# A change to a kernel

A Trainium2 kernel in raw Bass. Each change is traced through the code before it is run; then its result is given, and at the end why.

## The inputs

From the reference program:

~~~python
D_MODEL = 1024
BATCH = 1
SEQ = 128
DEPTH = 1
DEC_BATCH = 1
DEC_SEQ = 512
PAST_LEN = 128
GRID_W = 64
POS_BASE = 10000.0
N_DIR = 2
CONV_W = 4
LN_EPS = 1e-5
RMS_EPS = 1e-6
H_A = 4
DK_A = 128
DV_A = 128
QK_A = H_A * DK_A
W_A = H_A * DV_A
QKV_A = 2 * QK_A + W_A
CHUNK_A = 64
W_B = 512
NB_B = 4
BW_B = W_B // NB_B
LRU_C = 8.0
H_C = 4
DK_C = 128
DV_C = 128
QK_C = H_C * DK_C
W_C = H_C * DV_C
CHUNK_C = 64
N_GROUPS = 4
E_PER_GROUP = 8
N_EXPERTS = N_GROUPS * E_PER_GROUP
TOP_K = 2
D_EXPERT = 256
DN_ALPHA = (2 * DEPTH) ** 0.25
DN_BETA = (8 * DEPTH) ** -0.25
IN_SIZES = (QKV_A, W_B, W_A, N_DIR * H_A, N_DIR * H_A, W_B, QK_C, QK_C, W_C, W_C, N_DIR * H_C, N_DIR * H_C, 3 * D_MODEL)
N_IN = sum(IN_SIZES)
kernel_name = 'hybrid_bidir_deltanet_rglru_mlstm_hmoe_step'
~~~

The reference program's inputs, by name, type and shape:

~~~text
x_prompt: float32 [1, 128, 1024]
x_sample: float32 [1, 512, 1024]
state_delta: float32 [1, 1, 2, 4, 128, 128]
state_lru: float32 [1, 1, 2, 512]
state_mlstm_C: float32 [1, 1, 2, 4, 128, 128]
state_mlstm_n: float32 [1, 1, 2, 4, 128]
state_mlstm_m: float32 [1, 1, 2, 4]
c: float32 [1, 1024]
c_ctx: float32 [1024]
w_mod: float32 [1, 1024, 6144]
b_mod: float32 [1, 6144]
w_in: float32 [1, 1024, 8224]
conv_a: float32 [1, 4, 1536]
delta_a_log: float32 [1, 2, 4]
delta_dt_bias: float32 [1, 2, 4]
delta_norm: float32 [1, 128]
conv_b_w: float32 [1, 4, 512]
conv_b_b: float32 [1, 512]
lru_wa: float32 [1, 2, 4, 128, 128]
lru_ba: float32 [1, 2, 512]
lru_wx: float32 [1, 2, 4, 128, 128]
lru_bx: float32 [1, 2, 512]
lru_lambda: float32 [1, 2, 512]
mlstm_bi: float32 [1, 2, 4]
mlstm_bf: float32 [1, 2, 4]
mlstm_norm: float32 [1, 512]
w_pa: float32 [1, 512, 1024]
w_pb: float32 [1, 512, 1024]
w_pc: float32 [1, 512, 1024]
w_out: float32 [1, 1024, 1024]
ln1_g: float32 [1, 1024]
ln1_b: float32 [1, 1024]
ln2_g: float32 [1, 1024]
ln2_b: float32 [1, 1024]
w_rg: float32 [1, 1024, 4]
b_rg: float32 [1, 4]
w_re: float32 [1, 1024, 32]
b_re: float32 [1, 32]
w_e1: float32 [1, 32, 1024, 256]
w_e3: float32 [1, 32, 1024, 256]
w_e2: float32 [1, 32, 256, 1024]
~~~

## The kernel

This version passes the check below. Parts that the changes do not touch are left out, as marked.

~~~python
import math
import concourse.bass as bass
from concourse import mybir
F32 = mybir.dt.float32
I32 = mybir.dt.int32
ALU = mybir.AluOpType
ACT = mybir.ActivationFunctionType
AX = mybir.AxisListType.X
P = 128
D = 1024
KD = D // P
T_CTX, T_LAT = 128, 512
T = T_CTX + T_LAT
NT = T // P
H = 4
HD = 128
# ... lines 17 to 19 left out
NE = NG * EPG
DE = 256
# ... lines 22 to 25 left out
C_ID, C_TRI, C_ONE, C_NEG, C_SU, C_IOTA, C_COL = 0, 128, 384, 512, 768, 896, 1536
SPREAD = (lambda r: r, lambda r: r ^ 8, lambda r: 15 - r, lambda r: (7 - r) % 16)
ROW_AT = [16 * (p // 16) + SPREAD[p // 32](p % 16) for p in range(128)]
C_TOK1, C_TOKP = C_COL + 8, C_COL + 16
C_SEL = C_COL + 24
N_CONST = C_COL + 32
# ... lines 32 to 46 left out
class Steps:
    def __init__(self, nc, name, labels):
        self.sem = nc.alloc_semaphore(name)
        self.at = {x: n + 1 for n, x in enumerate(labels)}
        self.n, self.count = 0, len(labels)
        assert len(self.at) == len(labels), name
    def step(self, *label):
        self.n += 1
        assert self.at[label] == self.n, (label, self.at[label], self.n)
        return self.sem
    def after(self, *label):
        return self.at[label]
class LoopSteps(Steps):
    def credit(self, e):
        e.sem_inc(self.sem, self.count)
    def turn(self):
        self.n = 0
    def after(self, *label, turn):
        return (turn + 1) * self.count + self.at[label]
def program(nc, A, O, stop=99):
    cursor = [0]
    def sb(name, shape, dt=F32):
        n = 4
        for s in shape[1:]:
            n *= s
        off = cursor[0]
        cursor[0] = off + (n + 31) // 32 * 32
        assert cursor[0] <= 229344, (name, cursor[0])
        return nc.alloc_sbuf_tensor_at(name, list(shape), dt, offset=off)
    cursor[0] = (nc.sbuf_base + 63) // 64 * 64
    bank = [nc.alloc_psum_tensor(f"bank{i}", [P, 512], F32) for i in range(8)]
    def bc(ap, *shape):
        return ap.to_broadcast(list(shape))
    def heads(ap, n=HD):
        return ap.rearrange("p (h i) -> p h i", h=H)
    cst = sb("cst", [P, N_CONST])
# ... lines 83 to 97 left out
    ones = cst[:, C_ONE:C_ONE + P]
# ... lines 99 to 155 left out
    with nc.Block("ln1", no_gpsimd_drain=True) as block:
        @block.sync
        def _(sp):
            sp.dma_start(cond_in[:], A["cond"]).then_inc(got_cst, 16)
            sp.dma_start(vec[:], A["vecs"]).then_inc(got_cst, 16)
            sp.dma_start(cst[:, 0:P], A["consts"][:, 0:P]).then_inc(got_cst, 16)
            sp.dma_start(cst[:, C_COL:], A["consts"][:, C_COL:]).then_inc(got_cst, 16)
            for t in range(NT):
                sp.dma_start(x_sb[:, t, :], A["xs"][(t - 1) * P:t * P, :] if t else A["xp"]).then_inc(got_x[t], 16)
                if t == 0:
                    sp.dma_start(pos_c[:], A["pos"][0:P, D // 2:]).then_inc(got_pos, 16)
                    sp.dma_start(pos_r[:], A["pos"][:, 0:D // 2].rearrange("(t p) d -> p t d", p=P)).then_inc(got_pos, 16)
# ... lines 168 to 175 left out
            sp.dma_start(cst[:, P:C_COL], A["consts"][:, P:C_COL]).then_inc(got_lev, 16)
# ... lines 177 to 201 left out
        def _(dve):
# ... lines 203 to 207 left out
            for t in range(NT):
# ... lines 209 to 218 left out
                dve.wait_ge(vs.sem, vs.after("stat1", t))
# ... lines 220 to 366 left out
    with nc.Block("proj1", no_gpsimd_drain=True) as block:
# ... lines 368 to 542 left out
        def _(dve):
# ... lines 544 to 557 left out
            dve.tensor_tensor(spx[:, 0:40].rearrange("p (t s) -> p t s", s=8), smg[:, :, 8:16],
                              bc(row[:, R_DT:R_DT + 8].unsqueeze(1), P, NT, 8), ALU.add).then_inc(v1.step("sm", 1), 1)
            dve.tensor_tensor(spx[:, 40:80].rearrange("p (t s) -> p t s", s=8), smg[:, :, 24:32],
                              bc(row[:, R_BF:R_BF + 8].unsqueeze(1), P, NT, 8), ALU.add).then_inc(v1.step("sm", 2), 1)
            dve.tensor_tensor(smg[:, :, 16:24], smg[:, :, 16:24],
                              bc(row[:, R_BI:R_BI + 8].unsqueeze(1), P, NT, 8), ALU.add).then_inc(v1.step("sm", 3), 1)
# ... lines 564 to 570 left out
            dve.scalar_tensor_tensor(smg[:, :, 8:16], spx[:, 0:40].rearrange("p (t s) -> p t s", s=8), -1.0,
                                     bc(ea[:].unsqueeze(1), P, NT, 8), ALU.mult, ALU.mult).then_inc(v1.step("sm", 7), 1)
# ... lines 573 to 608 left out
            def unit(u):
# ... lines 610 to 677 left out
    def two(name, w=H * HD):
# ... lines 679 to 746 left out
    def both(*names):
# ... lines 748 to 775 left out
    for g in range(NT):
        more = g + 1 < NT
# ... lines 778 to 800 left out
    with nc.Block("delta", no_gpsimd_drain=True) as block:
# ... lines 802 to 874 left out
        def _(pe):
# ... lines 876 to 917 left out
            pe.matmul(bank[7][:, 120:160], ones, smg[:, :, 24:32], start=True, stop=True).then_inc(p3.step("gcs"), 1)
# ... lines 919 to 1034 left out
            for g in range(NT):
                more = g + 1 < NT
# ... lines 1037 to 1091 left out
            def square_sum(t):
# ... lines 1093 to 1098 left out
                pe.matmul(r_bank(n % 2)[:, :], ones, osq[:, t, :], start=True, stop=True).then_inc(p3.step("rms", t), 1)
# ... lines 1100 to 1115 left out
        def _(act):
# ... lines 1117 to 1213 left out
            for g in range(NT):
                more = g + 1 < NT
# ... lines 1216 to 1269 left out
        def _(dve):
# ... lines 1271 to 1276 left out
            for d in range(2):
                dve.tensor_tensor(aa[:, d, :, :], smg[:, :, 16 + 4 * d:20 + 4 * d], fc[:, 20 * d:20 * d + 20].rearrange("p (t h) -> p t h", h=H),
                                  ALU.subtract).then_inc(v3.step("a", d), 1)
            for d in range(2):
                dve.tensor_tensor(gx[:, 120 + 20 * d:140 + 20 * d].rearrange("p (t h) -> p t h", h=H),
                                  gx[:, 80:120].rearrange("p (t e) -> p t e", e=8)[:, :, 4 * d:4 * d + 4],
                                  gx[:, 40 + 20 * d:60 + 20 * d].rearrange("p (t h) -> p t h", h=H), ALU.subtract).then_inc(v3.step("diff", d), 1)
# ... lines 1284 to 1378 left out
            for g in range(NT):
                more = g + 1 < NT
# ... lines 1381 to 1522 left out
    def wide(d):
# ... lines 1524 to 1528 left out
    with nc.Block("mlstm", no_gpsimd_drain=True) as block:
# ... lines 1530 to 1635 left out
        def _(pe):
            def hd(t, h):
                return t[:, P * h:P * h + P]
            def gate(i):
# ... lines 1640 to 1647 left out
                mm.then_inc(p7.step("gate", i), 1)
# ... lines 1649 to 1714 left out
            def seven(x, p, banks, first_of, n):
                w, s_p = w_p[p % 2], w_s[p % 2]
                b = PAIRS[p][0]
                src, sums = (hT, hx) if x == "g" else (branch_y[b], yx[b - 1])
# ... lines 1719 to 1755 left out
            G_PAIR, Q_PAIR = ((bank[5], bank[4], bank[0]), 0, 4), ((bank[6], bank[7], bank[1]), 4, 2)
            ahead = None
            turns = [(1, "g", 3, 0), (1, "g", 4, 1), (1, "g", 6, 2), (1, "q", 6, 3), (2, "g", 1, 4)]
            for p in range(NPAIR):
                for x, (banks, first_of, n) in (("g", G_PAIR), ("q", Q_PAIR)):
# ... lines 1761 to 1766 left out
                    for i, _ in enumerate(products, 1 if x == "g" and p else 0):
                        if x == "q" and i == 4 and p + 1 < NPAIR:
                            ahead = seven("g", p + 1, *G_PAIR)
# ... lines 1770 to 1774 left out
        def _(act):
            def squash(i):
                act.wait_ge(p7.sem, p7.after("gate", i))
# ... lines 1778 to 1833 left out
        def _(dve):
# ... lines 1835 to 1854 left out
            def operand_sum(x, m):
# ... lines 1856 to 1858 left out
                if m == 1:
                    dve.wait_ge(p7.sem, p7.after("proj" if x else "gate", LOOP - 1))
# ... lines 1861 to 1879 left out
            for g in range(NT):
                for d in range(2):
                    dve.wait_ge(got_a[d], 16 * (g + 1))
                    dve.tensor_reduce(s4(d, X_AMAX), heads(am_[d][:]), AX, ALU.max).then_inc(v5.step("amax", g, d), 1)
# ... lines 1884 to 1887 left out
                for d in range(2):
                    dve.wait_ge(v5.sem, v5.after("am", g, d))
                    dve.tensor_reduce(s4(d, X_MLOC), heads(am_[d][:]), AX, ALU.max).then_inc(v5.step("mloc", g, d), 1)
# ... lines 1891 to 1895 left out
                for d in range(2):
                    dve.wait_ge(v5.sem, v5.after("Mend", g, d))
                    dve.tensor_tensor(s4(d, E_WINT), running(g, d), s4(d, X_M), ALU.subtract).then_inc(v5.step("e1", g, d), 1)
                for d in range(2):
                    dve.scalar_tensor_tensor(s4(d, E_EMT), fcol(g, d), -1.0, s4(d, X_M), ALU.mult,
                                             ALU.subtract).then_inc(v5.step("e2", g, d), 1)
                for d in range(2):
                    dve.tensor_tensor(s4(d, E_WTOK), aa[:, d, tile_of(g, d), :], s4(d, X_MEND), ALU.subtract).then_inc(v5.step("e3", g, d), 1)
                for d in range(2):
                    dve.tensor_tensor(s4(d, E_SINT), running(g, d), s4(d, X_MEND), ALU.subtract).then_inc(v5.step("e4", g, d), 1)
# ... lines 1906 to 1908 left out
                for d in range(2):
                    dve.tensor_tensor(heads(am_[d][:]), heads(am_[d][:]), bc(s4(d, X_M).unsqueeze(2), P, H, P),
                                      ALU.subtract).then_inc(v5.step("sub", g, d), 1)
# ... lines 1912 to 1915 left out
                for d in range(2):
                    dve.wait_ge(v5.sem, v5.after("pm", g, d))
                    dve.tensor_reduce(s4(d, X_DEN), heads(am_[d][:]), AX, ALU.add).then_inc(v5.step("dsum", g, d), 1)
# ... lines 1919 to 1931 left out
                for d in range(2):
                    dve.tensor_tensor(c_[d][:, :, 0:HD + 1], c_[d][:, :, 0:HD + 1], bc(s4(d, E_SINT).unsqueeze(2), P, H, HD + 1),
# ... lines 1934 to 1943 left out
                for d in range(2):
                    dve.wait_ge(p5.sem, p5.after("cu", g, d))
                    dve.wait_ge(v5.sem, v5.after("c0", g, d))
                    dve.tensor_tensor(c_[d][:, 0:3, 0:HD + 1], c_[d][:, 0:3, 0:HD + 1], wide(d)[:, :, 0:HD + 1], ALU.add)
# ... lines 1948 to 1967 left out
                for d in range(2):
# ... lines 1969 to 1972 left out
                    dve.tensor_tensor(value if again else heads(h_f[:, t, :]), value, bc(s4(d, X_DEN).unsqueeze(2), P, H, HD), ALU.mult).then_inc(v5.step("h", g, d), 1)
# ... lines 1974 to 1986 left out
            def norm(t):
# ... lines 1988 to 1991 left out
                for h in range(H):
                    x = h_f[:, t, P * h:P * h + P]
                    ins = dve.tensor_scalar(x, x, mv6[:, t, h, 0:1], rs6[:, t, h:h + 1], ALU.subtract, ALU.mult)
# ... lines 1995 to 2002 left out
            def four(x, p, banks, dst, between):
# ... lines 2004 to 2018 left out
                dve.tensor_tensor(q(1, 0), q(1, 0), o0, ALU.subtract).then_inc(v8c.step(x + "21", p), 1)
# ... lines 2020 to 2077 left out
            for p in range(NPAIR):
                four("g", p, (bank[5], bank[4], bank[0]), sg, gates_between(p))
                four("q", p, (bank[6], bank[7], bank[1]), pr, projections_between(p))
# ... lines 2081 to 2100 left out
    HS = 64
# ... lines 2102 to 2127 left out
    lv8 = turns8(NT, (0, ("g0", "res0", "s0", "g1", "res1", "s1", "mv", "rec", "gain", "x1", "t0", "t1", "mv2", "rec2",
                          "scale0", "scale1", "h20", "h21")))
    v8 = Steps(nc, "out_vector", lv8)
    a8 = Steps(nc, "out_scalar", turns8(NT + 2, (2, ("h0", "h1")), (0, ("sqrt", "sqrt2"))))
    g8 = Steps(nc, "out_gpsimd", [("pos", t) for t in range(1, NT)])
    p8 = Steps(nc, "out_tensor", turns8(NT + 3, (0, ("mix0", "mix1")), (3, ("lg",)), (2, ("tr0", "tr1"))))
    with nc.Block("out", no_gpsimd_drain=True) as block:
        @block.sync
        def _(sp):
            sp.dma_start(x1[:, 0, :], A["xp"]).then_inc(got_x2, 16)
            sp.dma_start(x1[:, 1:NT, :], A["xs"].rearrange("(t p) d -> p t d", p=P)).then_inc(got_x2, 16)
            sp.dma_start(pos2_c[:], A["pos"][0:P, D // 2:]).then_inc(got_x2, 16)
            sp.dma_start(pos2_r[:], A["pos"][:, 0:D // 2].rearrange("(t p) d -> p t d", p=P)).then_inc(got_x2, 16)
# ... lines 2141 to 2145 left out
            sp.wait_ge(g8.sem, g8.after("pos", NT - 1))
# ... lines 2147 to 2210 left out
        def _(pool):
            pool.wait_ge(got_x2, 64)
            for t in range(1, NT):
                lo, hi = x1[:, t, 0:D // 2], x1[:, t, D // 2:]
                pool.tensor_tensor(lo, lo, pos2_r[:, t - 1, :], ALU.add)
                pool.tensor_tensor(hi, hi, pos2_c[:], ALU.add).then_inc(g8.step("pos", t), 1)
        @block.vector
        def _(dve):
            half = lambda f: slice(512 * f, 512 * f + 512)
            def residual(t):
# ... lines 2221 to 2225 left out
                for f in range(2):
# ... lines 2227 to 2230 left out
                    if t:
                        dve.wait_ge(g8.sem, g8.after("pos", t))
# ... lines 2233 to 2236 left out
                dve.wait_ge(v8.sem, v8.after("s1", t))
                dve.bn_aggr(mv8[:, 0, t, :], st8[:, 0, :, :]).then_inc(v8.step("mv", t), 1)
            def norm(t):
                dve.wait_ge(a8.sem, a8.after("sqrt", t))
                dve.reciprocal(rs8[:, 0, t:t + 1], rs8[:, 0, t:t + 1]).then_inc(v8.step("rec", t), 1)
                dve.scalar_tensor_tensor(x1[:, t, :], x1[:, t, :], mv8[:, 0, t, 0:1], lnr[:, 0, :], ALU.subtract,
# ... lines 2243 to 2252 left out
            def norm2(t):
# ... lines 2254 to 2256 left out
                for f in range(2):
                    dve.scalar_tensor_tensor(m_[:, half(f)], x1[:, t, half(f)], mv8[:, 1, t, 0:1], rows[:, 3, c, half(f)], ALU.subtract,
# ... lines 2259 to 2272 left out
    NSTAT, NXH = 6, 2 * T // HS
    NSORT = NE - NSTAT
    QS = 32
    R_TOP, R_SOLO, R_PAIR = 2, 8, 14
    Q_STAT = 6 * R_TOP + 4 * (R_SOLO - R_TOP) + 2 * (R_PAIR - R_SOLO) + NSORT - R_PAIR
    Q_EXTRA = Q_STAT + 2 * NSTAT
    NP = QS * Q_EXTRA // P
    NX = NXH // 2
    NU = NP + NX
    NJ = T // HS
    U_SORT = NSTAT // 2
# ... lines 2284 to 2290 left out
    w1s = sb("w1s", [P, 13, NT])
    mk = sb("mk", [P, 2, NT, NE])
    mall = sb("mall", [P, NT, NE])
# ... lines 2294 to 2297 left out
    place = sb("place", [P, 2, NT])
    least = sb("least", [P, 2, NT, NU + 1])
    mku = sb("mku", [P, 2, NT, NU])
    rhs_off = cursor[0]
    rhs = sb("rhs", [P, 2, NT, 3, NU])
    ordm = nc.alloc_sbuf_tensor_at("ordm", [P, NSORT, NSORT], F32, offset=rhs_off)
    oneh = nc.alloc_sbuf_tensor_at("oneh", [P, 2 * NT, P], F32, offset=low_off)
    tmp_off = cursor[0]
    tmp = sb("tmp", [P, 2, NT, NE])
    tmp2 = nc.alloc_sbuf_tensor_at("tmp2", [P, NE, NJ], F32, offset=low_off + 5120)
    more = nc.alloc_sbuf_tensor_at("more", [P, 3, NE], F32, offset=low_off + 7456 + 8 * NU)
    vtmp = nc.alloc_sbuf_tensor_at("vtmp", [P, 3, 2 * NT, NE], F32, offset=tmp_off)
    whose = sb("whose", [P, NXH, NE])
    tab = nc.alloc_sbuf_tensor_at("tab", [P, 2, NU], F32, offset=low_off + 7456)
    lgt_off = route_base
    vals = nc.alloc_sbuf_tensor_at("vals", [P, 3, NE], F32, offset=lgt_off)
    srt = nc.alloc_sbuf_tensor_at("srt", [P, 8, NSORT], F32, offset=lgt_off + 384)
    assert cursor[0] <= route_base + 15008
# ... lines 2316 to 2323 stand in the diff
    kind = sb("kind", [P, 2, NU])
    assert cursor[0] <= hT_off
    xg = [nc.alloc_sbuf_tensor_at(f"xg{i}", [P, D], F32, offset=o) for i, o in enumerate((hT_off + 8192, ring_off + 6144))]
    zeroed = nc.alloc_semaphore("gather_zeroed")
    gathered = [nc.alloc_semaphore(f"gathered{i}") for i in range(2)]
    last_row = []
    TOP = [(0, [0]), (1, [0, 1]), (2, [1])]
    SOLO = [(3 + i, [R_TOP + i]) for i in range(R_SOLO - R_TOP)]
    PAIR = [(9 + i, [R_SOLO + 2 * i + h for h in range(2)]) for i in range(3)]
# ... lines 2333 to 2341 left out
    def loads_of(n):
        if n < U_SORT:
            return [2 * n, 2 * n + 1]
        if n < NP:
            return [NSTAT + RANKS.index(r) for r in TURNS[n - U_SORT][1]]
        return [NE + 2 * (n - NP) + h for h in range(2)]
    def user_of(load):
        return [n for n in range(NU) if load in loads_of(n)][-1]
    def new_loads(n):
        return [x for x in loads_of(n) if x not in loads_of(n - 1)]
# ... lines 2352 to 2363 stand in the diff
            load_second(sp, A["experts"][3], 3)
            for h in range(2):
# ... lines 2366 to 2371 stand in the diff
            act.activation(w8[:, 0, :, 0:NG], w8[:, 0, :, 0:NG], ACT.Exp).then_inc(a9.step("gexp"), 1)
            act.wait_ge(v9.sem, v9.after("dm"))
            act.activation(w1s[:, T_E, :], w1s[:, T_E, :], ACT.Exp).then_inc(a9.step("dexp"), 1)
        @block.gpsimd
        def _(pool):
            last_row.extend([pool.to_reg(T - 1), pool.to_reg(2 * T - 1)])
            for x in range(2):
                pool.memset(xg[x][:], 0.0).then_inc(zeroed, 1)
# ... lines 2380 to 2385 stand in the diff
                                        bounds_check=last_row[0], oob_is_err=False).then_inc(gathered[x], 16)
        @block.tensor
# ... lines 2388 to 2401 stand in the diff
                               start=(n == 0), stop=(n == 2 * NT - 1))
            mm.then_inc(p9.step("tab"), 1)
            filler(pe, 24)
        @block.vector
        def _(dve):
            s1 = lambda x: w1s[:, x, :]
            b_ = lambda ap, n: bc(ap.unsqueeze(2), P, NT, n)
            iota = lambda n: bc(cst[:, C_IOTA:C_IOTA + n].unsqueeze(1), P, NT, n)
            flat = lambda ap: ap.rearrange("p k t -> p (k t)")
            def done(name):
                dve.wait_ge(v9.sem, v9.after(name))
            dve.tensor_tensor(lgt[:], bank[6][:, 0:64 * NT].rearrange("p (t x) -> p t x", x=64)[:, :, 0:NG + NE],
                                  bc(row[:, R_BRG:R_BRG + NG + NE].unsqueeze(1), P, NT, NG + NE), ALU.add).then_inc(v9.step("lgt"), 1)
            done("lgt")
            lg, le = lgt[:, :, 0:NG], lgt[:, :, NG:].rearrange("p t (g e) -> p t g e", g=NG)
            def first_max(x, n, best, low, work, out, names):
                dve.tensor_reduce(s1(best), x, AX, ALU.max).then_inc(v9.step(names[0]), 1)
                done(names[0])
                dve.tensor_tensor(work, x, b_(s1(best), n), ALU.is_equal).then_inc(v9.step(names[1]), 1)
# ... lines 2421 to 2423 left out
                dve.tensor_reduce(s1(low), work, AX, ALU.min).then_inc(v9.step(names[3]), 1)
                done(names[3])
                dve.tensor_tensor(out, work, b_(s1(low), n), ALU.is_equal).then_inc(v9.step(names[4]), 1)
                done(names[4])
            first_max(lg, NG, G_MAX, G_MIN, w8[:, 1, :, 0:NG], ohg[:], ("gmax", "geq", "gv", "gmin", "goh"))
            group = bc(ohg[:].unsqueeze(3), P, NT, NG, EPG)
            dve.tensor_tensor(lw[:], le, group, ALU.mult).then_inc(v9.step("lsel0"), 1)
            done("lsel0")
            dve.tensor_reduce(w8[:, 2, :, :], lw[:].rearrange("p t g e -> p t e g"), AX, ALU.add).then_inc(v9.step("lsel1"), 1)
# ... lines 2433 to 2440 left out
            dve.tensor_tensor(by_group(mall[:]), group, bc(ohs[:].unsqueeze(2), P, NT, NG, EPG), ALU.mult).then_inc(v9.step("mall"), 1)
            for k in range(2):
                dve.tensor_tensor(by_group(mk[:, k, :, :]), group, bc(ohk[:, k, :, :].unsqueeze(2), P, NT, NG, EPG),
                                  ALU.mult).then_inc(v9.step(f"mk{k + 1}"), 1)
            dve.tensor_tensor(w8[:, 0, :, 0:NG], lg, b_(s1(G_MAX), NG), ALU.subtract).then_inc(v9.step("gsub"), 1)
            dve.tensor_tensor(s1(T_E), s1(T_M2), s1(T_M1), ALU.subtract).then_inc(v9.step("dm"), 1)
            dve.wait_ge(a9.sem, a9.after("gexp"))
            dve.tensor_reduce(s1(G_SUM), w8[:, 0, :, 0:NG], AX, ALU.add).then_inc(v9.step("gsum"), 1)
            done("gsum")
            dve.reciprocal(s1(G_P), s1(G_SUM)).then_inc(v9.step("gp"), 1)
            dve.wait_ge(a9.sem, a9.after("dexp"))
            dve.tensor_scalar(s1(T_S), s1(T_E), 1.0, None, ALU.add).then_inc(v9.step("s"), 1)
# ... lines 2453 to 2480 stand in the diff
            dve.scalar_tensor_tensor(wide, pos, 2.0, few, ALU.mult, ALU.add).then_inc(v9.step("six"), 1)
            done("two")
            dve.scalar_tensor_tensor(room, pos, float(R_SOLO), twos, ALU.is_lt, ALU.add).then_inc(v9.step("room0"), 1)
            done("six")
            dve.scalar_tensor_tensor(both_, wide, 20.0, pos, ALU.min, ALU.add).then_inc(v9.step("four"), 1)
            dve.tensor_scalar(few, pos, float(R_PAIR), 1.0, ALU.is_lt, ALU.add).then_inc(v9.step("room1"), 1)
            done("four")
            dve.scalar_tensor_tensor(vals[:, 0, some], both_, 34.0, pos, ALU.min, ALU.add).then_inc(v9.step("base"), 1)
            done("room1")
            dve.scalar_tensor_tensor(vals[:, 2, some], room, 2.0, few, ALU.mult, ALU.add).then_inc(v9.step("room"), 1)
            done("room")
            dve.scalar_tensor_tensor(more[:, 2, :], vals[:, 2, :], -float(QS), count, ALU.mult, ALU.add).then_inc(v9.step("left"), 1)
            done("left")
            dve.scalar_tensor_tensor(tmp2[:], bc(cst[:, C_IOTA:C_IOTA + NJ].unsqueeze(1), P, NE, NJ), float(HS), bc(more[:, 2, :].unsqueeze(2), P, NE, NJ),
                                     ALU.mult, ALU.is_lt).then_inc(v9.step("more0"), 1)
            done("more0")
            dve.tensor_reduce(more[:, 0, :], tmp2[:], AX, ALU.add).then_inc(v9.step("more"), 1)
            done("more")
            dve.tensor_tensor_scan(more[:, 1, :], ones[:, 0:NE], more[:, 0, :], 0.0, ALU.mult, ALU.add).then_inc(v9.step("upto"), 1)
            done("upto")
            dve.tensor_tensor(more[:, 2, :], more[:, 1, :], more[:, 0, :], ALU.subtract).then_inc(v9.step("before"), 1)
            done("before")
            dve.scalar_tensor_tensor(more[:, 2, :], more[:, 2, :], float(HS // QS), vals[:, 2, :], ALU.mult, ALU.subtract).then_inc(v9.step("behind"), 1)
            done("behind")
            dve.scalar_tensor_tensor(vals[:, 1, :], more[:, 2, :], float(Q_EXTRA), vals[:, 0, :], ALU.add, ALU.subtract).then_inc(v9.step("jump"), 1)
            done("jump")
            dve.tensor_tensor(vtmp[:], bc(mk[:].rearrange("p k t e -> p (k t) e").unsqueeze(1), P, 3, 2 * NT, NE),
                              bc(vals[:].unsqueeze(2), P, 3, 2 * NT, NE), ALU.mult).then_inc(v9.step("off"), 1)
            done("off")
            dve.tensor_reduce(hj[:], vtmp[:], AX, ALU.add).then_inc(v9.step("off1"), 1)
            done("off1")
            dve.scalar_tensor_tensor(flat(beyond[:]), hj[:, 2, :], float(QS), flat(rk[:]), ALU.mult, ALU.is_le).then_inc(v9.step("q"), 1)
# ... lines 2513 to 2517 left out
            dve.scalar_tensor_tensor(slot[:], slot[:], float(QS), rk[:], ALU.mult, ALU.add).then_inc(v9.step("slot"), 1)
            done("slot")
            pairs = lambda ap: ap.rearrange("p k t e -> p (k t) e")
            dve.scalar_tensor_tensor(pairs(least[:]), bc(cst[:, C_IOTA:C_IOTA + NU + 1].unsqueeze(1), P, 2 * NT, NU + 1), float(P),
                                     bc(flat(slot[:]).unsqueeze(2), P, 2 * NT, NU + 1), ALU.mult, ALU.is_le).then_inc(v9.step("least"), 1)
            done("least")
            dve.tensor_reduce(flat(place[:]), pairs(least[:])[:, :, 1:NU + 1], AX, ALU.add).then_inc(v9.step("unit"), 1)
            done("unit")
# ... lines 2526 to 2537 stand in the diff
            dve.wait_ge(p9.sem, p9.after("tab"))
            slots = bank[1][:, 0:2 * NU].rearrange("p (a e) -> p a e", a=2)
            dve.tensor_scalar(tab[:], slots, 1.0, 65536.0, ALU.is_lt, ALU.mult).then_inc(v9.step("tab"), 1)
            done("tab")
            dve.scalar_tensor_tensor(idx[:], slots, -1.0, tab[:], ALU.add, ALU.add).then_inc(v9.step("idx"), 1)
# ... lines 2543 to 2564 stand in the diff
    yo = [nc.alloc_sbuf_tensor_at(f"yo{i}", [P, D], F32, offset=o) for i, o in enumerate((route_base + 8192, rows_off + 40960))]
    uh = nc.alloc_sbuf_tensor_at("uh", [P, 2, DE], F32, offset=ring_off + 18432)
    hidT = nc.alloc_sbuf_tensor_at("hidT", [P, 2, 2 * P], F32, offset=route_base + 12288)
    scattered = [nc.alloc_semaphore(f"scattered{i}") for i in range(2)]
    EXPERT = lambda n: A["experts"][bass.ds(n, 1)].rearrange("a p n -> (a p) n")
    class Marks:
        def __init__(self, name, labels):
            self.sem = {x: nc.alloc_semaphore(f"{name}_{x}") for x in labels}
    pt_m = Marks("te", ("xT", "hT", "f1a", "f1", "f2"))
# ... lines 2574 to 2584 left out
    def sync_units(sp):
        def first_half(expert, x, i):
            if x == 6:
                sp.wait_ge(x1_sent, 16 * NT)
            else:
                sp.wait_ge(pt_m.sem[("f1a", "f1")[i]], user_of(in_slot(x)[-2]) + 1)
            load_half(sp, EXPERT(expert), x, i)
        def first_halves(expert, x):
            for i in range(2):
# ... lines 2594 to 2600 stand in the diff
            load_second(sp, EXPERT(expert), x % 7)
        def sorted_loads(load, n):
            for x in new_loads(n):
                if x > NSTAT + 1 or (load is second and x > NSTAT):
                    load(expert_of(x), x)
        def extra_loads(load, n):
# ... lines 2607 to 2613 stand in the diff
            if x == NSTAT:
                second(expert_of(x), x)
        for n in range(U_SORT, NP):
            sorted_loads(first_halves, n)
            if n > U_SORT:
                sorted_loads(second, n - 1)
        units = sp.value_load(extra[0:1, 0:1], min_val=0, max_val=NXH)
        extra_loads(first_halves, NP)
        sorted_loads(second, NP - 1)
        def rest(n):
            with sp.If(on(units, n)):
                if n + 1 < NU:
                    extra_loads(first_halves, n + 1)
                extra_loads(second, n)
                if n + 1 < NU:
# ... lines 2629 to 2636 left out
        def all_scattered(n):
            with sp.If(on(units, n)):
                sp.wait_ge(scattered[n % 2], in2(n))
                if n + 1 < NU:
# ... lines 2641 to 2643 left out
        for t in range(NT):
            for cs, got in [(slice(0, 512), got_y0), (slice(512, D), got_y[0])] if t == 0 else [(slice(0, D), got_y[t])]:
# ... lines 2646 to 2648 left out
    def pool_units(pool):
        def prepare(n):
# ... lines 2651 to 2654 left out
            if n >= 2:
                pool.tensor_copy(ig[:, n % 6, :], idx[:, 0, unit_at(n):unit_at(n) + 1])
            pool.tensor_copy(gsc[:, n % 6, :], gate[:, unit_at(n):unit_at(n) + 1]).then_inc(po_m.sem["small"], 1)
            if n >= 2:
                pool.wait_ge(po_m.sem["small"], n + 1)
                pool.indirect_dma_start(xg[n % 2][:], None, h2d, bass.IndirectOffsetOnAxis(ig[:, n % 6, :], 0),
                                        bounds_check=last_row[0], oob_is_err=False).then_inc(gathered[n % 2], 16)
        def scatter(n):
            if n >= 2:
                pool.wait_ge(scattered[n % 2], in2(n - 2))
            pool.tensor_copy(isc[:, n % 6, :], idx[:, 1, unit_at(n):unit_at(n) + 1]).then_inc(po_m.sem["rows"], 1)
# ... lines 2666 to 2674 left out
        units = pool.value_load(extra[0:1, 0:1], min_val=0, max_val=NXH)
# ... lines 2676 to 2682 left out
        def rest(n):
            with pool.If(on(units, n)):
                if n + 4 < NU:
# ... lines 2686 to 2690 left out
                if n + 1 < NU:
# ... lines 2692 to 2694 left out
    def pe_units(pe):
        def xT(n):
            pe.wait_ge(gathered[n % 2], in2(n))
# ... lines 2698 to 2719 left out
        def parts(n):
            w = P // len(loads_of(n))
            return [(slice(w * h, w * h + w), x) for h, x in enumerate(loads_of(n))]
# ... lines 2723 to 2758 left out
        units = pe.value_load(extra[0:1, 0:1], min_val=0, max_val=NXH)
        def xT_if(n):
            if n < NU:
# ... lines 2762 to 2764 left out
        def ffn1_if(n):
            if n < NU:
# ... lines 2767 to 2780 left out
        def rest(n):
            with pe.If(on(units, n)):
# ... lines 2783 to 2789 left out
                if n + 1 < NU:
# ... lines 2791 to 2794 left out
    def act_units(act):
# ... lines 2796 to 2817 left out
        units = act.value_load(extra[0:1, 0:1], min_val=0, max_val=NXH)
        def x_if(n):
            if n < NU:
# ... lines 2821 to 2823 left out
        def tanh_if(n):
            if n < NU:
# ... lines 2826 to 2834 left out
        def rest(n):
            with act.If(on(units, n)):
# ... lines 2837 to 2839 left out
                if n + 1 < NU:
# ... lines 2841 to 2843 left out
    def dve_units(dve):
# ... lines 2845 to 2877 left out
        units = dve.value_load(extra[0:1, 0:1], min_val=0, max_val=NXH)
        def x_if(n):
            if n < NU:
# ... lines 2881 to 2883 left out
        def hid_if(n):
            if n < NU:
# ... lines 2886 to 2888 left out
        def row_if(n):
            if n < NU:
# ... lines 2891 to 2901 left out
        def rest(n):
            with dve.If(on(units, n)):
# ... lines 2904 to 2907 left out
                if n + 1 < NU:
# ... lines 2909 to 2934 left out
    v11 = Steps(nc, "final_vector", turns8(NT + 1, (0, ("res0", "res1", "sum", "mv")), (1, ("rec", "gain", "out"))))
    a11 = Steps(nc, "final_scalar", [(x, t) for t in range(NT) for x in ("square", "sqrt")])
    p11 = Steps(nc, "final_tensor", [("sum", t) for t in range(NT)])
    with nc.Block("final", no_gpsimd_drain=True) as block:
# ... lines 2939 to 2955 left out
        def _(act):
            for t in range(NT):
                act.wait_ge(v11.sem, v11.after("mv", t))
                act.activation(yt[:, t, 1, :], x1[:, t, :], ACT.Square, bias=mv11[:, t, 0:1], accum_out=mv11[:, t, 1:2]).then_inc(
# ... lines 2960 to 2963 left out
        def _(dve):
            def residual(t):
                dve.wait_ge(got_x1[t], 16)
                dve.wait_ge(p11.sem, p11.after("sum", t))
                for f in range(2):
                    fs = slice(512 * f, 512 * f + 512)
                    dve.scalar_tensor_tensor(x1[:, t, fs], x1[:, t, fs], ALPHA, bank[2 * (t % 4) + f][:, :], ALU.mult, ALU.add,
                                             accum_out=st11[:, f, t:t + 1]).then_inc(v11.step(f"res{f}", t), 1)
# ... lines 2972 to 2991 left out
def host_layout(i):
# ... lines 2993 to 3019 left out
    for b, name in enumerate(("w_pa", "w_pb", "w_pc")):
        gate = w_in[:, 5152 + D * b:5152 + D * (b + 1)].reshape(KD, P, KD, P)
        gate, proj = gate.transpose(2, 1, 0, 3), f[name][0].reshape(4, P, KD, P).transpose(2, 1, 0, 3)
# ... lines 3023 to 3029 left out
    first = experts[:, :, :KD * 2 * DE].reshape(NE, P, KD, 2, DE)
# ... lines 3031 to 3036 left out
def shape_constants():
# ... lines 3038 to 3057 left out
    pos = np.concatenate([np.sin(ar), np.cos(ar), np.sin(ac), np.cos(ac)], axis=-1).astype(np.float32)
# ... lines 3059 to 3078 left out
~~~

## The check

Each version is built for the chip and then run in the instruction-level simulator with its race detector on. The run must end, and the outputs must be finite and agree with the reference within bounds. A version can fail by a data race, a semaphore race, a deadlock, NaN or inf, wrong values, a read of memory that it has not written, or a refusal by the build. The simulator fills memory that was never written with NaN and refuses most reads of bytes that still belong to an earlier tile.

## Change 1, to the kernel above

~~~diff
--- before.py
+++ after.py
@@ -2316,8 +2316,8 @@
     cursor[0] = low_off + 8192
     idx = sb("idx", [P, 2, NU], I32)
     gate = sb("gate", [P, NU])
-    extra = sb("extra", [P, 1 + NXH], I32)
-    order = sb("order", [P, NSORT], I32)
+    extra = sb("extra", [P, 2], I32)
+    order = sb("order", [P, 1], I32)
     ig = sb("ig", [P, 6, 1], I32)
     isc = sb("isc", [P, 6, 1], I32)
     gsc = sb("gsc", [P, 6, 1])
@@ -2352,12 +2352,13 @@
     G_MAX, G_MIN, G_SUM, G_P, T_M1, T_M2, T_N1, T_N2, T_E, T_S, W_1, W_2, _ = range(13)
     lv9 = ["lgt", "gmax", "geq", "gv", "gmin", "goh", "lsel0", "lsel1", "m1", "eq1", "v1", "mn1", "oh1", "le2",
            "m2", "eq2", "v2", "mn2", "oh2", "ohs", "mall", "mk1", "mk2", "gsub", "dm", "gsum", "gp", "s", "r", "w1", "w2"]
-    lv9 += ["stat0", "stat1", "rank", "rank1", "key", "ahead", "pos", "top", "two", "six", "room0", "four", "room1", "base", "room", "left",
+    lv9 += ["stat0", "stat1", "row_no", "row_at", "key_at", "key", "ahead", "rank", "rank1", "top", "two", "six", "room0", "four", "room1", "base", "room", "left",
             "more0", "more", "upto", "before", "behind", "jump", "off", "off1", "q", "w", "u", "slot"]
-    lv9 += ["least", "unit", "place", "mku", "rhs0", "rhs1", "rhs2"] + [("oneh", n) for n in range(2 * NT)]
-    lv9 += ["tab", "idx", "gate", "kind0", "kind1", "whose", "whose1", "extra", "n_extra", "ord0", "ord1", "ord2", "order"]
+    lv9 += ["least", "unit", "place", "mku", "rhs2"] + [("oneh", n) for n in range(2 * NT)]
+    lv9 += ["tab", "idx", "gate", "kind0", "kind1", "ord", "order", "whose", "extra", "n_extra"]
     v9 = Steps(nc, "route_vector", [x if isinstance(x, tuple) else (x,) for x in lv9])
-    a9, p9 = Steps(nc, "route_scalar", [("gexp",), ("dexp",)]), Steps(nc, "route_tensor", [("rank",), ("tab",)])
+    a9, p9 = Steps(nc, "route_scalar", [("gexp",), ("dexp",)]), Steps(nc, "route_tensor", [("count",), ("rank",), ("pos",), ("tab",)])
+    g9 = Steps(nc, "route_gpsimd", [("rhs0",), ("rhs1",)])
     with nc.Block("route", no_gpsimd_drain=True) as block:
         @block.sync
         def _(sp):
@@ -2366,6 +2367,7 @@
                 load_first(sp, A["experts"][4 + h], 4 + h)
             load_second(sp, A["experts"][4], 4)
             sp.wait_ge(v9.sem, v9.after("order"))
+            sp.wait_ge(gathered[0], 16)
         @block.scalar
         def _(act):
             act.wait_ge(v9.sem, v9.after("gsub"))
@@ -2380,6 +2382,11 @@
             pool.wait_ge(zeroed, 2)
             for x in range(3):
                 pool.wait_ge(sent8[x], 16 * len(range(x, NT, 3)))
+            first = cst[:, C_TOK1:C_TOK1 + NT].unsqueeze(1)
+            both = cst[:, C_TOK1:C_TOK1 + 16].rearrange("p (k t) -> p k t", k=2)[:, :, 0:NT]
+            pool.wait_ge(v9.sem, v9.after("mku"))
+            pool.tensor_tensor(rhs[:, :, :, 0, :], mku[:], bc(first.unsqueeze(3), P, 2, NT, NU), ALU.mult).then_inc(g9.step("rhs0"), 1)
+            pool.tensor_tensor(rhs[:, :, :, 1, :], mku[:], bc(both.unsqueeze(3), P, 2, NT, NU), ALU.mult).then_inc(g9.step("rhs1"), 1)
             pool.wait_ge(v9.sem, v9.after("idx"))
             for x in range(2):
                 pool.indirect_dma_start(xg[x][:], None, h2d, bass.IndirectOffsetOnAxis(idx[:, 0, unit_at(x):unit_at(x) + 1], 0),
@@ -2388,14 +2395,20 @@
         def _(pe):
             filler(pe, 14)
             pe.wait_ge(v9.sem, v9.after("mall"))
+            for t in range(NT):
+                mm = pe.matmul(bank[2][0:NSORT, 0:2], mall[:, t, NSTAT:NE], ones[:, 0:2], start=(t == 0), stop=(t == NT - 1))
+            mm.then_inc(p9.step("count"), 1)
             pe.matmul(bank[0][:, 0:NE * NT], cst[:, C_SU:C_SU + P], mall[:].rearrange("p t e -> p (t e)"),
                       start=True, stop=False, skip_group_check=True)
             for j in range(1, NT + 1):
                 mm = pe.matmul(bank[0][:, NE * j:NE * NT + NE], ones, mall[:, 0:NT + 1 - j, :].rearrange("p t e -> p (t e)"),
                                start=False, stop=(j == NT), skip_group_check=True)
             mm.then_inc(p9.step("rank"), 1)
+            pe.wait_ge(v9.sem, v9.after("ahead"))
+            pe.matmul(bank[3][:, 0:NSORT], ones[0:NSORT, 0:P], srt[0:NSORT, 6, :], start=True, stop=True).then_inc(p9.step("pos"), 1)
             filler(pe, 48)
             pe.wait_ge(v9.sem, v9.after("rhs2"))
+            pe.wait_ge(g9.sem, g9.after("rhs1"))
             for n in range(2 * NT):
                 pe.wait_ge(v9.sem, v9.after("oneh", n))
                 mm = pe.matmul(bank[1][:, 0:3 * NU], oneh[:, n, :], rhs[:, n % 2, n // 2, :, :].rearrange("p a e -> p (a e)"),
@@ -2453,28 +2466,35 @@
             done("s")
             dve.reciprocal(s1(T_S), s1(T_S)).then_inc(v9.step("r"), 1)
             done("r")
-            dve.tensor_tensor(s1(W_1), s1(T_S), s1(G_P), ALU.mult).then_inc(v9.step("w1"), 1)
+            dve.scalar_tensor_tensor(s1(W_1), s1(T_S), 0.5, s1(G_P), ALU.mult, ALU.mult).then_inc(v9.step("w1"), 1)
             done("w1")
             dve.tensor_tensor(s1(W_2), s1(W_1), s1(T_E), ALU.mult).then_inc(v9.step("w2"), 1)
             dve.tensor_scalar(vals[:, 0, 0:NSTAT], cst[:, C_IOTA:C_IOTA + NSTAT], 2.0, float(Q_STAT), ALU.mult, ALU.add).then_inc(v9.step("stat0"), 1)
             dve.memset(vals[:, 2, 0:NSTAT], float(HS // QS)).then_inc(v9.step("stat1"), 1)
+            row_no, row_at, key_at, ordered, over = (srt[:, 7, x:x + 1] for x in range(5))
+            larger = srt[:, 6, :]
+            dve.tensor_scalar(row_no, cst[:, C_TOK1:C_TOK1 + 1], -1.0, None, ALU.add).then_inc(v9.step("row_no"), 1)
+            dve.tensor_scalar(row_at, cst[:, C_TOK1:C_TOK1 + 1], float(NSTAT - 1), None, ALU.add).then_inc(v9.step("row_at"), 1)
+            done("row_at")
+            dve.wait_ge(p9.sem, p9.after("count"))
+            dve.scalar_tensor_tensor(key_at[0:NSORT, :], bank[2][0:NSORT, 0:1], float(NE), row_at[0:NSORT, :], ALU.mult,
+                                     ALU.subtract).then_inc(v9.step("key_at"), 1)
             dve.wait_ge(p9.sem, p9.after("rank"))
             rank = bank[0][:, 0:NE * NT].rearrange("p (t e) -> p t e", e=NE)
             count = bank[0][:, NE * NT:NE * NT + NE]
+            key, few, wide, both_, room, twos = (srt[:, x, :] for x in range(6))
+            pos = bank[3][:, 0:NSORT]
+            some = slice(NSTAT, NE)
+            dve.scalar_tensor_tensor(key, bank[0][:, NE * NT + NSTAT:NE * NT + NE], float(NE), cst[:, C_IOTA + NSTAT:C_IOTA + NE],
+                                     ALU.mult, ALU.subtract).then_inc(v9.step("key"), 1)
+            done("key")
+            dve.scalar_tensor_tensor(larger[0:NSORT, :], key[0:NSORT, :], key_at[0:NSORT, :], ones[0:NSORT, 0:NSORT], ALU.is_lt,
+                                     ALU.mult).then_inc(v9.step("ahead"), 1)
             dve.tensor_tensor(tmp[:], mk[:], bc(rank.unsqueeze(1), P, 2, NT, NE), ALU.mult).then_inc(v9.step("rank"), 1)
             done("rank")
             dve.tensor_reduce(rk[:], tmp[:], AX, ALU.add).then_inc(v9.step("rank1"), 1)
             done("rank1")
-            key, pos, few, wide, both_, room, twos = (srt[:, x, :] for x in range(7))
-            some = slice(NSTAT, NE)
-            dve.scalar_tensor_tensor(key, bank[0][:, NE * NT + NSTAT:NE * NT + NE], float(NE), cst[:, C_IOTA + NSTAT:C_IOTA + NE],
-                                     ALU.mult, ALU.subtract).then_inc(v9.step("key"), 1)
-            done("key")
-            dve.tensor_tensor(ordm[:], bc(key.unsqueeze(1), P, NSORT, NSORT), bc(key.unsqueeze(2), P, NSORT, NSORT),
-                              ALU.is_gt).then_inc(v9.step("ahead"), 1)
-            done("ahead")
-            dve.tensor_reduce(pos, ordm[:], AX, ALU.add).then_inc(v9.step("pos"), 1)
-            done("pos")
+            dve.wait_ge(p9.sem, p9.after("pos"))
             dve.tensor_scalar(few, pos, 2.0, 4.0, ALU.mult, ALU.min).then_inc(v9.step("top"), 1)
             dve.tensor_scalar(twos, pos, float(R_TOP), None, ALU.is_lt).then_inc(v9.step("two"), 1)
             done("top")
@@ -2526,12 +2546,8 @@
             dve.scalar_tensor_tensor(place[:], place[:], -float(P), slot[:], ALU.mult, ALU.add).then_inc(v9.step("place"), 1)
             dve.tensor_tensor(mku[:], least[:, :, :, 0:NU], least[:, :, :, 1:NU + 1], ALU.subtract).then_inc(v9.step("mku"), 1)
             done("mku")
-            first = cst[:, C_TOK1:C_TOK1 + NT].unsqueeze(1)
-            both = cst[:, C_TOK1:C_TOK1 + 16].rearrange("p (k t) -> p k t", k=2)[:, :, 0:NT]
-            dve.tensor_tensor(rhs[:, :, :, 0, :], mku[:], bc(first.unsqueeze(3), P, 2, NT, NU), ALU.mult).then_inc(v9.step("rhs0"), 1)
-            dve.tensor_tensor(rhs[:, :, :, 1, :], mku[:], bc(both.unsqueeze(3), P, 2, NT, NU), ALU.mult).then_inc(v9.step("rhs1"), 1)
-            dve.scalar_tensor_tensor(rhs[:, :, :, 2, :], mku[:], 0.5, bc(w1s[:, W_1:W_1 + 2, :].unsqueeze(3), P, 2, NT, NU), ALU.mult,
-                                     ALU.mult).then_inc(v9.step("rhs2"), 1)
+            dve.tensor_tensor(rhs[:, :, :, 2, :], mku[:], bc(w1s[:, W_1:W_1 + 2, :].unsqueeze(3), P, 2, NT, NU),
+                              ALU.mult).then_inc(v9.step("rhs2"), 1)
             for n in range(2 * NT):
                 dve.tensor_scalar(oneh[:, n, :], cst[:, C_IOTA:C_IOTA + P], place[:, n % 2, n // 2:n // 2 + 1], None,
                                   ALU.is_equal).then_inc(v9.step("oneh", n), 1)
@@ -2543,22 +2559,15 @@
             dve.tensor_scalar(gate[:], bank[1][:, 2 * NU:3 * NU], 1.0, None, ALU.mult).then_inc(v9.step("gate"), 1)
             dve.tensor_scalar(kind[:, 0, :], bank[1][:, 0:NU], float(P), None, ALU.is_le).then_inc(v9.step("kind0"), 1)
             dve.tensor_scalar(kind[:, 1, :], bank[1][:, 0:NU], float(P), None, ALU.is_gt).then_inc(v9.step("kind1"), 1)
-            sums = bc(more[:, 1, :].unsqueeze(1), P, NXH, NE)
-            dve.tensor_tensor(whose[:], sums, bc(cst[:, C_IOTA:C_IOTA + NXH].unsqueeze(2), P, NXH, NE), ALU.is_le).then_inc(v9.step("whose"), 1)
+            dve.scalar_tensor_tensor(ordm[:, 0, :], pos, row_no, cst[:, C_IOTA + NSTAT:C_IOTA + NE], ALU.is_equal, ALU.mult,
+                                     accum_out=ordered).then_inc(v9.step("ord"), 1)
+            done("ord")
+            dve.tensor_scalar(order[:], ordered, 1.0, None, ALU.mult).then_inc(v9.step("order"), 1)
+            dve.scalar_tensor_tensor(whose[:, 0, :], more[:, 1, :], row_no, ones[:, 0:NE], ALU.is_le, ALU.mult,
+                                     accum_out=over).then_inc(v9.step("whose"), 1)
             done("whose")
-            dve.tensor_reduce(tmp2[:, 0:NXH, 0], whose[:], AX, ALU.add).then_inc(v9.step("whose1"), 1)
-            done("whose1")
-            dve.tensor_scalar(extra[:, 1:1 + NXH], tmp2[:, 0:NXH, 0], float(NE - 1), None, ALU.min).then_inc(v9.step("extra"), 1)
+            dve.tensor_scalar(extra[:, 1:2], over, float(NE - 1), None, ALU.min).then_inc(v9.step("extra"), 1)
             dve.tensor_scalar(extra[:, 0:1], more[:, 1, NE - 1:NE], 1.0, None, ALU.mult).then_inc(v9.step("n_extra"), 1)
-            dve.tensor_tensor(ordm[:], bc(pos.unsqueeze(1), P, NSORT, NSORT), bc(cst[:, C_IOTA:C_IOTA + NSORT].unsqueeze(2), P, NSORT, NSORT),
-                              ALU.is_equal).then_inc(v9.step("ord0"), 1)
-            done("ord0")
-            dve.tensor_tensor(ordm[:], ordm[:], bc(cst[:, C_IOTA + NSTAT:C_IOTA + NE].unsqueeze(1), P, NSORT, NSORT),
-                              ALU.mult).then_inc(v9.step("ord1"), 1)
-            done("ord1")
-            dve.tensor_reduce(key, ordm[:], AX, ALU.add).then_inc(v9.step("ord2"), 1)
-            done("ord2")
-            dve.tensor_scalar(order[:], key, 1.0, None, ALU.mult).then_inc(v9.step("order"), 1)
     if stop <= 9:
         return dict(locals())
     xgT = nc.alloc_sbuf_tensor_at("xgT", [P, 2, KD, P], F32, offset=route_base)
@@ -2594,7 +2603,7 @@
                 first_half(expert, x, i)
         def expert_of(x):
             r = RANKS[x - NSTAT]
-            return sp.value_load(order[0:1, r:r + 1], min_val=0, max_val=NE - 1)
+            return sp.value_load(order[r:r + 1, 0:1], min_val=0, max_val=NE - 1)
         def second(expert, x):
             if x >= 7:
                 sp.wait_ge(pt_m.sem["f2"], user_of(x - 7) + 1)
@@ -2607,7 +2616,7 @@
             u = 2 * (n - NP)
             for h, x in enumerate(loads_of(n)):
                 with sp.If(units > u + h):
-                    load(sp.value_load(extra[0:1, 1 + u + h:2 + u + h], min_val=0, max_val=NE - 1), x)
+                    load(sp.value_load(extra[u + h:u + h + 1, 1:2], min_val=0, max_val=NE - 1), x)
         assert NSTAT == 6
         for x in (NSTAT, NSTAT + 1):
             first_halves(expert_of(x), x)
~~~

### Trace

1. The diff, in order.
   - `extra` becomes [P, 2] and `order` [P, 1], both I32.
   - `lv9` is relabelled, `p9` gains "count" and "pos", and `g9` is new.
   - SP also waits on `gathered[0]` >= 16.
   - Pool takes the `rhs` writes for planes 0 and 1.
   - PE gains count matmuls into `bank[2][0:NSORT, 0:2]`, a pos matmul into `bank[3][:, 0:NSORT]`, and a `g9` wait.
   - DVE folds 0.5 into `w1`, writes `srt` rows 6 and 7, and keeps `pos` in PSUM.
   - The order and owner lists are built one per partition with `accum_out`.
   - `value_load` takes partition r or u + h.

2. Constants. NSORT = 32 - 6 = 26 and NXH = 1280/64 = 20, so NX = 10. Q_STAT = 12 + 24 + 12 + 12 = 60 and Q_EXTRA = 72. NP = 32*72/128 = 18 and NU = 28. Partitions 0..25 hold `order` and 0..19 hold `extra` column 1, all below 128. Both tensors shrink (84 to 8 bytes, 104 to 4), so space is not at issue.

3. Do the labels match the issue order? DVE issues row_no, row_at, key_at, key, ahead, rank, rank1, top; the list has that order. The middle is mku, rhs2, then ten `oneh`. The tail is tab, idx, gate, kind0, kind1, ord, order, whose, extra, n_extra in both places. PE issues count 1, rank 2, pos 3, tab 4, and Pool issues rhs0 1, rhs1 2. The assertion in `step` holds for each.

4. Count. `mall[:, t, NSTAT:NE]` is stationary with K = 128 and M = 26, and `ones[:, 0:2]` is moving. The output is 26 partitions by 2 columns, started at t = 0 and accumulated through t = 4. It gives the tokens of expert 6 + p on partition p. Bank 0 columns 160..191 hold the same counts along the free axis, as before. The j = 1 matmul reaches them with their bits clear, because the first matmul's start cleared the bank.

5. Keys. If `C_TOK1` column 0 is p + 1, `row_no` is p and `row_at` is p + 6. The constant's fill is left out, but `idx` subtracts 1 from its sums and `kind` compares them with P, which fits. `key_at` = 32*count - (6 + p), and `key[j]` = 32*count - (6 + j). `larger[p, j]` = (key[j] < key_at[p]) * 1. Summing over p counts the experts ahead of j, the sum that the old `is_gt` reduction formed. Equality occurs only at p = j and gives 0. Largest keys are near 40960, exact in fp32.

6. Are these reads written and ordered? `key_at` follows `done("row_at")` and the count wait. `larger` follows `done("key")`, and that value also covers key_at, which is earlier on the same counter. PE reads `srt[0:26, 6, :]` after "ahead"; only partitions 0..25 are written and only those are read. The old `twos` row 6 is now row 5, so nothing later overwrites `larger`. DVE waits for "pos" before its first use of `bank[3]`.

7. Does `srt` row 7 land on live data? It spans `lgt_off` + 1112 to + 1216. `lgt` takes 736 bytes rounded; some declarations after it are left out. `ohg` takes 96 and `lw` takes 640. With those before `w1s`, the region ends at 1472 or later, so `w1s`, `mk` and `mall` lie beyond row 7. The last reads of the early routing tensors precede "gsum" and "w1", both waited on before `row_no`. The declaration already had 8 rows, so the index is in bounds.

8. PSUM operands. Each instruction with `pos` and a second tensor has one PSUM tensor: `wide` with `few`, `room` with `twos`, `both_` with `wide`, `vals` with `both_`, and `ord` with `cst`. The Trainium skill's PSUM page says VectorE may take at most one tensor input from PSUM, and the limit is kept. `key_at` has one as well. Other engines in `bank[3]`: PE writes bank 1 for "tab" and DVE reads bank 3, which are separate banks. The body of `filler` is left out, so its bank is unknown; no printed line puts it on bank 2 or 3.

9. Pool. It waits for v9 "mku" and reads `mku` and `cst`, all SBUF. It writes planes 0 and 1 of `rhs` while DVE writes plane 2, so the bytes are disjoint. PE waits for rhs2 and for g9 = 2 before the matmuls, which replaces the ordering formerly carried by v9. Does Pool block? It first waits for `zeroed` and `sent8`, from its own memsets and the previous block's transfers, neither of which needs PE here.

10. `ordm` aliases `rhs`. `ord` writes `ordm[:, 0, :]`, 104 bytes, over `rhs`. DVE has already passed the p9 "tab" wait. That completes after all ten matmuls read `rhs`, and they followed Pool's writes. The early use of `ordm` is gone, so Pool's writes have no older reader to race.

11. Weights. The old gate was mku * 0.5 * W. Now W_1 = T_S * 0.5 * G_P and W_2 = W_1 * T_E, so both carry the half once. `rhs2` multiplies by W only. No other printed reader of W_1 exists.

12. Lists. At partition r, `ord` sums (pos[j] == r) * (6 + j), the expert of rank r, as the old three-step form gave. At partition 0 this is the fullest expert, at 25 the last. `whose` sums (sums[e] <= p), the old count, capped at 31. Does the accumulator add when op1 is mult? `residual` in "final" uses the same output for a sum with op1 add; the skill describes an accumulator output without tying it to op1, so a small doubt stays. Both results are read only after `done("ord")` and `done("whose")`.

13. SP waits for "order" only, while `whose`, `extra` and `n_extra` now follow it. Can SP load `extra` early? The loads are in the unit functions after the route block. The block boundary must order engines: at the route block's start DVE reads `bank[6]`, PE's logits, with no printed wait. PE, ACT and Pool also reach `value_load(extra...)` through that boundary. An unprinted wait could not be judged here.

14. `gathered[0]` reaches 16 from Pool's first gather, which depends on `idx` and earlier stores, not on SP. The next increment comes from a later unit, past the boundary. No cycle forms and no second increment competes.

15. `value_load(order[r:r + 1, 0:1])` starts at partitions up to 25. It is a register load of one element, not a lane operand, and the bytes are written on all partitions. The Trainium skill does not say that such a load has a start restriction.

16. Weighing: the arithmetic matches the old form, and every new cross-engine edge has a wait. The riskiest new access is PE reading Pool's `rhs` planes, closed by `pe.wait_ge(g9.sem, g9.after("rhs1"))`. Residual doubt lies in the unseen `filler` bank, the accumulator's operation, and the late `extra` write. The forecast is a pass.

Verdict before the run: it passes the check (chance of passing: 83 in 100).

### Result

The version passed the check.

## Why change 1 passed

A near version read memory that it had not written, or went out of bounds:

~~~text
RuntimeError: Attempt to read data for sbuf tensor picked_6934 (id: 203) accessed memory that's potentially conflicting with
  - vtmp_6931 (line 2309, 
~~~

From that version to this one:

~~~diff
--- before.py
+++ after.py
@@ -2308,7 +2308,5 @@
     more = nc.alloc_sbuf_tensor_at("more", [P, 3, NE], F32, offset=low_off + 7456 + 8 * NU)
     vtmp = nc.alloc_sbuf_tensor_at("vtmp", [P, 3, 2 * NT, NE], F32, offset=tmp_off)
-    whose = sb("whose", [P, NE])
-    larger = sb("larger", [P, NSORT])
-    picked = sb("picked", [P, 5])
+    whose = sb("whose", [P, NXH, NE])
     tab = nc.alloc_sbuf_tensor_at("tab", [P, 2, NU], F32, offset=low_off + 7456)
     lgt_off = route_base
@@ -2408,5 +2406,5 @@
             mm.then_inc(p9.step("rank"), 1)
             pe.wait_ge(v9.sem, v9.after("ahead"))
-            pe.matmul(bank[3][:, 0:NSORT], ones[0:NSORT, 0:P], larger[0:NSORT, :], start=True, stop=True).then_inc(p9.step("pos"), 1)
+            pe.matmul(bank[3][:, 0:NSORT], ones[0:NSORT, 0:P], srt[0:NSORT, 6, :], start=True, stop=True).then_inc(p9.step("pos"), 1)
             filler(pe, 48)
             pe.wait_ge(v9.sem, v9.after("rhs2"))
@@ -2474,5 +2472,6 @@
             dve.tensor_scalar(vals[:, 0, 0:NSTAT], cst[:, C_IOTA:C_IOTA + NSTAT], 2.0, float(Q_STAT), ALU.mult, ALU.add).then_inc(v9.step("stat0"), 1)
             dve.memset(vals[:, 2, 0:NSTAT], float(HS // QS)).then_inc(v9.step("stat1"), 1)
-            row_no, row_at, key_at, ordered, over = (picked[:, x:x + 1] for x in range(5))
+            row_no, row_at, key_at, ordered, over = (srt[:, 7, x:x + 1] for x in range(5))
+            larger = srt[:, 6, :]
             dve.tensor_scalar(row_no, cst[:, C_TOK1:C_TOK1 + 1], -1.0, None, ALU.add).then_inc(v9.step("row_no"), 1)
             dve.tensor_scalar(row_at, cst[:, C_TOK1:C_TOK1 + 1], float(NSTAT - 1), None, ALU.add).then_inc(v9.step("row_at"), 1)
@@ -2565,5 +2564,5 @@
             done("ord")
             dve.tensor_scalar(order[:], ordered, 1.0, None, ALU.mult).then_inc(v9.step("order"), 1)
-            dve.scalar_tensor_tensor(whose[:], more[:, 1, :], row_no, ones[:, 0:NE], ALU.is_le, ALU.mult,
+            dve.scalar_tensor_tensor(whose[:, 0, :], more[:, 1, :], row_no, ones[:, 0:NE], ALU.is_le, ALU.mult,
                                      accum_out=over).then_inc(v9.step("whose"), 1)
             done("whose")
~~~

The easiest break is `row_no`. It is written before the sort and read only in "ord" and "whose", after `vtmp` has been written in "off". `vtmp` is placed at `tmp_off` and takes 3·10·32·4 = 3840 bytes per partition, while `tmp` reserves 2·5·32·4 = 1280. The remaining 2560 bytes belong to whatever `sb` hands out next.

In this version that is `whose = sb("whose", [P, NXH, NE])`, 20·32·4 = 2560 bytes, exactly the tail. `whose` is written only after `done("off1")`, when `vtmp` has had its last read. The long-lived scalars are in `srt[:, 7, x:x + 1]`, at `lgt_off` + 1112 onward, which later printed writes to `srt` rows 0 to 5 and to `vals` do not touch.

The near version shrank `whose` to 128 bytes, so `larger` fell at `tmp_off` + 1408 and `picked` at + 1536, both inside `vtmp`. `larger` is read before "off"; `row_no` is not. The message names a read of `picked` conflicting with `vtmp`; the reading instruction is likely "ord", the first printed read of `row_no` after "off".

The rule is the check's own: most reads of bytes that another tensor has taken are refused. The overlap comes from the code. The near version on a chip: not run.

The trace in hindsight. The forecast was right. Step 7 came nearest: it asked whether `srt` row 7 lands on live data and put the row before `mk` and `mall`. No step computed the extent of `vtmp` or asked whether a write between `row_no` and its late reads could cover it, so the risk that broke the near version was only partly closed.

False: step 5, "Largest keys are near 40960". If a token picks two distinct experts, one expert counts at most 640 tokens, so a key is at most 32·640 - 6 = 20474; still exact.

Steps 5, 7, 8 and 13 rest partly on left-out lines: the constant's fill, the declarations after `lgt`, the body of `filler`, unprinted waits. The pass settles for the simulator the accumulator with `ALU.mult`, the register load from partition r, and the late `extra` write.

To carry over. When a scratch value gets a new home and must live across later phases, add up in bytes every tensor placed by fixed offset nearby, such as `vtmp` over `tmp`, and check for writes between the value's first write and last read. A declaration that looks oversized may be reserving the tail of such an overlay.
